# Reordered start of the first projection, split weight loads, regrouped matmuls, and attention with queries and keys projected in token order

A Trainium2 kernel in Tile, reviewed for correctness before it was run.

## The reference

~~~python
import jax
import jax.numpy as jnp
from jax import lax
import numpy as np
D_MODEL = 2048
BATCH = 1
SEQ = 256
DEPTH = 1
HGRN_HEAD_DIM = 128
HGRN_HEADS = D_MODEL // HGRN_HEAD_DIM
HGRN_WIDTH = HGRN_HEADS * HGRN_HEAD_DIM
HGRN_CHUNK = 32
ATTN_GROUPS = ((128, 1), (512, 4), (2048, 16))
ATTN_HEADS_PER_GROUP = 4
HEAD_DIM = 128
ATTN_QKV_WIDTH = len(ATTN_GROUPS) * 3 * ATTN_HEADS_PER_GROUP * HEAD_DIM
ATTN_OUT_WIDTH = ATTN_HEADS_PER_GROUP * HEAD_DIM
ROPE_THETA = 500000.0
ROPE_DIM = HEAD_DIM // 4
N_BRANCHES = 2
IN_COLS = 5 * HGRN_WIDTH + ATTN_QKV_WIDTH + N_BRANCHES * D_MODEL
D_FF = ((8 * D_MODEL // 3 + 255) // 256) * 256
DEEPNORM_ALPHA = (2.0 * DEPTH) ** 0.25
DEEPNORM_BETA = (8.0 * DEPTH) ** -0.25
LN_EPS = 1e-5
NEG_INF = -1e30
kernel_name = 'hybrid_hgrn2_dilated_attn_macaron_deepnorm'
def layer_norm(x, g, b):
    xf = x.astype(jnp.float32)
    mu = jnp.mean(xf, axis=-1, keepdims=True)
    var = jnp.mean(jnp.square(xf - mu), axis=-1, keepdims=True)
    return ((xf - mu) * lax.rsqrt(var + LN_EPS) * g + b).astype(x.dtype)
def swiglu(x, w_in, w_out):
    gate, up = jnp.split(x @ w_in, 2, axis=-1)
    return (jax.nn.silu(gate) * up) @ w_out
def partial_rope(t, pos):
    t = t.astype(jnp.float32)
    inv_freq = ROPE_THETA ** (-jnp.arange(0, ROPE_DIM, 2, dtype=jnp.float32) / ROPE_DIM)
    ang = pos.astype(jnp.float32)[:, None] * inv_freq
    cos = jnp.cos(ang)[None, :, None, None, :]
    sin = jnp.sin(ang)[None, :, None, None, :]
    t1, t2, rest = jnp.split(t, [ROPE_DIM // 2, ROPE_DIM], axis=-1)
    return jnp.concatenate([t1 * cos - t2 * sin, t2 * cos + t1 * sin, rest], axis=-1)
def dilated_window_attention(q, k, v, window, dilation):
    b_, s_, h_, dh = q.shape
    half = window // (2 * dilation)
    seg = s_ // dilation
    blk = half
    n_blk = -(-seg // blk)
    seg_p = n_blk * blk
    def to_residue(t):
        t = t.reshape(b_, seg, dilation, h_, dh).transpose(0, 2, 3, 1, 4)
        return jnp.pad(t, ((0, 0), (0, 0), (0, 0), (0, seg_p - seg), (0, 0)))
    def neighbours(t):
        t = jnp.pad(t, ((0, 0), (0, 0), (0, 0), (blk, blk), (0, 0)))
        t = t.reshape(b_, dilation, h_, n_blk + 2, blk, dh)
        return jnp.concatenate([t[:, :, :, :-2], t[:, :, :, 1:-1], t[:, :, :, 2:]], axis=4)
    qr = to_residue(q).reshape(b_, dilation, h_, n_blk, blk, dh)
    kr = neighbours(to_residue(k))
    vr = neighbours(to_residue(v))
    qi = jnp.arange(seg_p).reshape(n_blk, blk, 1)
    kj = (jnp.arange(n_blk)[:, None, None] - 1) * blk + jnp.arange(3 * blk)[None, None, :]
    valid = (jnp.abs(qi - kj) <= half) & (kj >= 0) & (kj < seg)
    s = jnp.einsum('brhnqe,brhnke->brhnqk', qr, kr).astype(jnp.float32) * (HEAD_DIM ** -0.5)
    s = jnp.where(valid, s, NEG_INF)
    m = jnp.max(s, axis=-1, keepdims=True)
    p = jnp.exp(s - m)
    denom = jnp.sum(p, axis=-1, keepdims=True)
    o = jnp.einsum('brhnqk,brhnke->brhnqe', p, vr.astype(jnp.float32)) / denom
    lse = (m + jnp.log(denom))[..., 0]
    o = o.reshape(b_, dilation, h_, seg_p, dh)[:, :, :, :seg]
    o = o.transpose(0, 3, 1, 2, 4).reshape(b_, s_, h_, dh)
    lse = lse.reshape(b_, dilation, h_, seg_p)[:, :, :, :seg]
    lse = lse.transpose(0, 3, 1, 2).reshape(b_, s_, h_)
    return o, lse
def dilated_attention_mixer(h_qkv):
    b_, s_, _ = h_qkv.shape
    qkv = h_qkv.reshape(b_, s_, len(ATTN_GROUPS), 3, ATTN_HEADS_PER_GROUP, HEAD_DIM)
    pos = jnp.arange(s_)
    q = partial_rope(qkv[:, :, :, 0], pos)
    k = partial_rope(qkv[:, :, :, 1], pos)
    v = qkv[:, :, :, 2]
    outs, lses = [], []
    for g, (window, dilation) in enumerate(ATTN_GROUPS):
        o_g, lse_g = dilated_window_attention(q[:, :, g], k[:, :, g], v[:, :, g], window, dilation)
        outs.append(o_g)
        lses.append(lse_g)
    w = jax.nn.softmax(jnp.stack(lses, axis=0), axis=0)
    o = jnp.sum(w[..., None] * jnp.stack(outs, axis=0), axis=0)
    return o.reshape(b_, s_, ATTN_OUT_WIDTH)
def hgrn2_chunk_scan(q, f, v):
    b_, s_, h_, dk = q.shape
    dv = v.shape[-1]
    n_chunks = s_ // HGRN_CHUNK
    def chunks(t):
        return t.reshape(b_, n_chunks, HGRN_CHUNK, h_, t.shape[-1]).transpose(0, 3, 1, 2, 4)
    qc, fc, vc = chunks(q), chunks(f), chunks(v)
    kc = 1.0 - fc
    cum = jnp.cumsum(jnp.log(fc), axis=3)
    cum_last = cum[:, :, :, -1:]
    q_dec = qc * jnp.exp(cum)
    k_dec = kc * jnp.exp(-cum)
    k_end = kc * jnp.exp(cum_last - cum)
    tril = jnp.tril(jnp.ones((HGRN_CHUNK, HGRN_CHUNK), dtype=bool))
    a = jnp.where(tril, jnp.einsum('bhncd,bhnsd->bhncs', q_dec, k_dec), 0.0)
    o_intra = jnp.einsum('bhncs,bhnsv->bhncv', a, vc)
    decay = jnp.exp(cum_last[:, :, :, 0])
    def step(state, inp):
        q_n, k_n, v_n, dec_n = inp
        o_n = jnp.einsum('bhcd,bhdv->bhcv', q_n, state)
        state = dec_n[..., None] * state + jnp.einsum('bhcd,bhcv->bhdv', k_n, v_n)
        return state, o_n
    xs = (jnp.moveaxis(q_dec, 2, 0), jnp.moveaxis(k_end, 2, 0),
          jnp.moveaxis(vc, 2, 0), jnp.moveaxis(decay, 2, 0))
    _, o_inter = lax.scan(step, jnp.zeros((b_, h_, dk, dv), jnp.float32), xs)
    o = o_intra + jnp.moveaxis(o_inter, 0, 2)
    return o.transpose(0, 2, 3, 1, 4).reshape(b_, s_, h_, dv)
def bidirectional_hgrn2(hq, hf_fwd, hf_bwd, hi, hog, lb_fwd, lb_bwd, layer, norm_g):
    b_, s_, _ = hq.shape
    def heads(t):
        return t.astype(jnp.float32).reshape(b_, s_, HGRN_HEADS, HGRN_HEAD_DIM)
    def forget(hf, lb_table):
        lb = jnp.cumsum(jax.nn.softmax(lb_table.astype(jnp.float32), axis=0), axis=0)[layer]
        return heads(lb + (1.0 - lb) * jax.nn.sigmoid(hf.astype(jnp.float32)))
    q = heads(jax.nn.silu(hq.astype(jnp.float32)))
    i = heads(hi)
    f_f = forget(hf_fwd, lb_fwd)
    f_b = forget(hf_bwd, lb_bwd)
    rev = lambda t: jnp.flip(t, axis=1)
    o = hgrn2_chunk_scan(q, f_f, i) + rev(hgrn2_chunk_scan(rev(q), rev(f_b), rev(i)))
    o = o * lax.rsqrt(jnp.mean(jnp.square(o), axis=-1, keepdims=True) + LN_EPS)
    return o.reshape(b_, s_, HGRN_WIDTH) * norm_g * jax.nn.silu(hog.astype(jnp.float32))
def hybrid_mixer(h, w_in, lb_fwd, lb_bwd, layer, hgrn_norm_g, w_a, w_b, w_out):
    proj = h @ w_in
    splits = np.cumsum([HGRN_WIDTH] * 5 + [ATTN_QKV_WIDTH]).tolist()
    hq, hf_fwd, hf_bwd, hi, hog, h_qkv, h_gate = jnp.split(proj, splits, axis=-1)
    y_a = bidirectional_hgrn2(hq, hf_fwd, hf_bwd, hi, hog, lb_fwd, lb_bwd, layer,
                              hgrn_norm_g).astype(h.dtype) @ w_a
    y_b = dilated_attention_mixer(h_qkv).astype(h.dtype) @ w_b
    g_a, g_b = jnp.split(jax.nn.sigmoid(h_gate), N_BRANCHES, axis=-1)
    return (g_a * y_a + g_b * y_b) @ w_out
def setup_inputs(seed: int = 0) -> dict:
    key = jax.random.key(seed)
    ks = jax.random.split(key, 18)
    def normal(k, shape):
        return jax.random.normal(k, shape, jnp.float32)
    def dense(k, shape, scale=1.0):
        return normal(k, shape) * (shape[-2] ** -0.5) * scale
    def gain(k, shape):
        return 1.0 + 0.02 * normal(k, shape)
    def bias(k, shape):
        return 0.02 * normal(k, shape)
    return {
        'x': normal(ks[0], (BATCH, SEQ, D_MODEL)),
        'ffn1_w_in': dense(ks[1], (DEPTH, D_MODEL, 2 * D_FF)),
        'ffn1_w_out': dense(ks[2], (DEPTH, D_FF, D_MODEL), DEEPNORM_BETA),
        'ln1_g': gain(ks[3], (DEPTH, D_MODEL)),
        'ln1_b': bias(ks[4], (DEPTH, D_MODEL)),
        'mix_w_in': dense(ks[5], (DEPTH, D_MODEL, IN_COLS)),
        'hgrn_lb_fwd': 0.1 * normal(ks[6], (DEPTH + 1, HGRN_WIDTH)),
        'hgrn_lb_bwd': 0.1 * normal(ks[7], (DEPTH + 1, HGRN_WIDTH)),
        'hgrn_norm_g': gain(ks[8], (DEPTH, HGRN_WIDTH)),
        'w_branch_a': dense(ks[9], (DEPTH, HGRN_WIDTH, D_MODEL), DEEPNORM_BETA),
        'w_branch_b': dense(ks[10], (DEPTH, ATTN_OUT_WIDTH, D_MODEL), DEEPNORM_BETA),
        'mix_w_out': dense(ks[11], (DEPTH, D_MODEL, D_MODEL), DEEPNORM_BETA),
        'ln2_g': gain(ks[12], (DEPTH, D_MODEL)),
        'ln2_b': bias(ks[13], (DEPTH, D_MODEL)),
        'ffn2_w_in': dense(ks[14], (DEPTH, D_MODEL, 2 * D_FF)),
        'ffn2_w_out': dense(ks[15], (DEPTH, D_FF, D_MODEL), DEEPNORM_BETA),
        'ln3_g': gain(ks[16], (DEPTH, D_MODEL)),
        'ln3_b': bias(ks[17], (DEPTH, D_MODEL)),
    }
def reference(x, ffn1_w_in, ffn1_w_out, ln1_g, ln1_b, mix_w_in, hgrn_lb_fwd, hgrn_lb_bwd,
              hgrn_norm_g, w_branch_a, w_branch_b, mix_w_out, ln2_g, ln2_b,
              ffn2_w_in, ffn2_w_out, ln3_g, ln3_b):
    h = x
    for layer in range(DEPTH):
        h = layer_norm(DEEPNORM_ALPHA * h + 0.5 * swiglu(h, ffn1_w_in[layer], ffn1_w_out[layer]),
                       ln1_g[layer], ln1_b[layer])
        mix = hybrid_mixer(h, mix_w_in[layer], hgrn_lb_fwd, hgrn_lb_bwd, layer, hgrn_norm_g[layer],
                           w_branch_a[layer], w_branch_b[layer], mix_w_out[layer])
        h = layer_norm(DEEPNORM_ALPHA * h + mix, ln2_g[layer], ln2_b[layer])
        h = layer_norm(DEEPNORM_ALPHA * h + 0.5 * swiglu(h, ffn2_w_in[layer], ffn2_w_out[layer]),
                       ln3_g[layer], ln3_b[layer])
    return h
_drawn_inputs = setup_inputs
def setup_inputs(seed=0):
    import zlib
    import numpy as np
    out = dict(_drawn_inputs(seed))
    spreads = {}
    factors = {'ln1_g': 2.894,
     'ln1_b': 2.676,
     'hgrn_lb_fwd': 8.0,
     'hgrn_lb_bwd': 8.0,
     'hgrn_norm_g': 84.319,
     'w_branch_b': 2.933,
     'ln2_g': 2.873,
     'ln2_b': 2.748,
     'ln3_g': 24.497,
     'ln3_b': 23.865}
    for name, (base, spread) in spreads.items():
        noise = np.random.default_rng([zlib.crc32(name.encode()), seed]).standard_normal(out[name].shape)
        drawn = base * np.exp(spread * noise) if base else spread * noise
        out[name] = jnp.asarray(drawn.astype(out[name].dtype))
    for name, factor in factors.items():
        out[name] = (out[name] * factor).astype(out[name].dtype)
    return out
~~~

## The kernel before

This version passed the check below.

Parts that the change does not touch are left out, as marked.

~~~python
from contextlib import ExitStack
from itertools import groupby
import numpy as np
import concourse.bass as bass
import concourse.tile as tile
from concourse import mybir
from concourse.masks import make_identity
from concourse._compat import with_exitstack
F32 = mybir.dt.float32
F32R = mybir.dt.float32r
I32 = mybir.dt.int32
AF = mybir.ActivationFunctionType
OP = mybir.AluOpType
PSUM = bass.MemoryType.PSUM
P = 128
SEQ = 256
NT = SEQ // P
D = 2048
KD = D // P
DFF = 5632
NHEAD = 16
HCHUNK = 32
GROUPS = 3
AHEADS = 4
QKV0 = 5 * D
GATE0 = QKV0 + GROUPS * 3 * AHEADS * P
ALPHA = 2.0 ** 0.25
EPS = 1e-5
SCALE = float(P) ** -0.5
RAW = 2048
HALF = RAW // 2
MAGIC = float(0x5F3759DF)
NOSYNC = mybir.DependencyInfo(mybir.DependencyClass.NoSync, mybir.DependencyReason.DATA)
def rows(x, k, t):
    return x[:, k, t * P:(t + 1) * P]
class Job:
    def __init__(self, w, row0, nk, c0, C, x, evac, pre=None, post=None, tpost=None, head=0, tail=0,
                 dims=False, lhs=rows, room=None, mid=None, hook=None):
        self.w, self.row0, self.nk, self.c0, self.C = w, row0, nk, c0, C
        self.x, self.evac, self.pre, self.post, self.tpost = x, evac, pre, post, tpost
        self.head, self.tail, self.dims, self.lhs = head, tail, dims, lhs
        self.room, self.mid, self.hook = room, mid, hook
    def steps(self):
        n = self.nk * self.C // RAW
        s = [[r] for r in range(n)]
        if self.head:
            s[:self.head] = [list(range(self.head))]
        if self.tail:
            s[-self.tail:] = [list(range(n - self.tail, n))]
        return s
@with_exitstack
def kernel_body(ctx, tc, x, ffn1_in, ffn1_out, ln1_g, ln1_b, mix_in, lb_fwd, lb_bwd,
# ... lines 53 to 58 left out
    const = ctx.enter_context(tc.tile_pool(name="const", bufs=1))
    wraw = ctx.enter_context(tc.tile_pool(name="wraw", bufs=3))
    wsp = ctx.enter_context(tc.tile_pool(name="wsp", bufs=4))
    big = ctx.enter_context(tc.tile_pool(name="big", bufs=1))
    small = ctx.enter_context(tc.tile_pool(name="small", bufs=2))
    psa = ctx.enter_context(tc.tile_pool(name="psa", bufs=6, space=PSUM))
    pst = ctx.enter_context(tc.tile_pool(name="pst", bufs=2, space=PSUM))
    ident = const.tile([P, P], F32, name="ident")
    make_identity(nc, ident)
    hmask = const.tile([P, 3, P], F32, name="hmask")
    lbw = const.tile([P, 2, NHEAD], F32, name="lbw")
    oml = const.tile([P, 2, NHEAD], F32, name="oml")
    ngT = const.tile([P, NHEAD], F32, name="ngT")
    acc = big.tile([P, NT, D], F32, name="acc")
    const.tile([P, 48], F32, name="fill")
    small.tile([P, 72], F32, name="fill", bufs=1)
    def new_x():
        hl = big.tile([P, KD, 2, SEQ], F32R, tag="xHL", name="xHL")
        return hl[:, :, 0], hl[:, :, 1], hl
    def tp_tile():
        return pst.tile([P, 512], F32, tag="tp", name="tp")
    def transpose4(srcs):
        ps = tp_tile()
        for i, s in enumerate(srcs):
            nc.tensor.transpose(out=ps[:, i * P:(i + 1) * P], in_=s, identity=ident)
        return ps
    def split(ps, H, L):
        nc.scalar.copy(out=H, in_=ps)
        nc.vector.tensor_sub(out=L, in0=ps, in1=H.bitcast(F32))
    def rsqrt(y, v, n):
        z = small.tile([P, n], F32, tag=f"rs{n}", name="rsz")
        nc.vector.tensor_scalar(y.bitcast(I32), v.bitcast(I32), 1, None, op0=OP.logical_shift_right)
        nc.vector.tensor_scalar(y.bitcast(I32), y.bitcast(I32), -1.0, MAGIC, op0=OP.mult, op1=OP.add)
        for i in range(3):
            if n == 1:
                nc.vector.scalar_tensor_tensor(z, y, v, y, op0=OP.mult, op1=OP.mult)
            else:
                nc.vector.tensor_mul(z, y, y)
                nc.vector.tensor_mul(z, z, v)
            if i < 2:
                nc.vector.scalar_tensor_tensor(y, z, -3.0 * 4.0 ** i, y, op0=OP.add, op1=OP.mult)
            else:
                nc.vector.tensor_scalar(z, z, -768.0, -1.0 / 8192.0, op0=OP.add, op1=OP.mult)
                return nc.vector.tensor_mul(y, y, z)
    fast, slow = [], []
    def step(q):
        try:
# ... lines 106 to 109 left out
    def pump(budget=2.6):
        while budget > 0 and (fast or slow):
            budget -= step(fast if fast else slow)
    def drain(q):
        while q:
            step(q)
    def load(job, r, parts=1):
        kk = RAW // job.C
        room = job.room(r) if job.room else None
        raw = wraw.tile([P, RAW], F32, tag="raw", name="raw")
        kp = kk // parts
        for q in range(0, kk, kp):
            r0 = (job.row0 + r * kk + q) * P
            nc.sync.dma_start(out=raw[:, q * job.C:(q + kp) * job.C].rearrange("p (k c) -> p k c", k=kp),
                              in_=job.w[r0:r0 + kp * P, job.c0:job.c0 + job.C].rearrange("(k p) c -> p k c", p=P))
        hl = []
        for h in range(2):
            if room:
                H, L = (a[:, h * HALF:(h + 1) * HALF] for a in room)
            else:
                H = wsp.tile([P, HALF], F32R, tag="wH", name="wH")
                L = wsp.tile([P, HALF], F32R, tag="wL", name="wL")
            s = raw[:, h * HALF:(h + 1) * HALF]
            both = nc.scalar.copy(out=H, in_=s), nc.vector.tensor_sub(out=L, in0=s, in1=H.bitcast(F32))
            if parts > 1:
                for ins in both:
                    tc.keep_in_program_order(ins)
            hl.append((H, L))
        return hl
    fences = []
    def fence(ins):
        es = ExitStack()
        es.enter_context(tc.issue_after(ins.ins))
        fences.append([es, 2])
    def run(jobs, prologue):
        chunks = [(j, r) for j in jobs for r in range(j.nk * j.C // RAW)]
        index = {c: i for i, c in enumerate(chunks)}
        loaded = {}
        def need(i):
            if i < len(chunks) and i not in loaded:
                loaded[i] = load(*chunks[i], parts=2 if i == 0 else 1)
        prologue(need)
        steps = [(job, rs) for job in jobs for rs in job.steps()]
        for n, (job, rs) in enumerate(steps):
            C, kk, nb = job.C, RAW // job.C, job.C // 512
            i0 = index[job, rs[0]]
            for i in range(i0, i0 + len(rs)):
                need(i)
            for i in range(len(steps[n + 1][1]) if n + 1 < len(steps) else 0):
                need(i0 + len(rs) + i)
            if rs[0] == 0:
                if job.pre:
                    job.pre()
                keys = range(4) if job.dims else [(t, j) for t in range(NT) for j in range(nb)]
                job.ps = {k: psa.tile([P, 512], F32, tag="acc", name="ps") for k in keys}
            xH, xL, *both = job.x()
            done = (rs[-1] + 1) * kk == job.nk
            def terms(rs=rs):
                for r in rs:
                    hl = loaded[index[job, r]]
                    for q in range(kk):
                        H, L = hl[q * 2 // kk]
                        k, o = r * kk + q, (q % (kk // 2)) * C
                        for n, (a, b) in enumerate(((xH, H), (xH, L), (xL, H))):
                            yield k, a, b, o, k == 0 and n == 0, k == job.nk - 1 and n == 2
            def mm(t, j, a, k, b, o, first, last):
                nc.tensor.matmul(out=job.ps[t, j], lhsT=job.lhs(a, k, t),
                                 rhs=b[:, o + j * 512:o + (j + 1) * 512], start=first, stop=last)
            def finish(t):
                for j in range(nb):
                    job.evac(t, j, job.ps[t, j])
                if job.tpost:
                    job.tpost(t)
            if job.dims:
                xHL = both[0].rearrange("p k l s -> p k (l s)")
                for pr in range(2):
                    for k, g in groupby(terms(), key=lambda v: v[0]):
                        (_, _, H, o, _, _), (_, _, L, _, _, _) = list(g)[:2]
                        for h in (2 * pr, 2 * pr + 1):
                            c = slice(o + h * P, o + (h + 1) * P)
                            nc.tensor.matmul(out=job.ps[h], lhsT=H[:, c], rhs=xHL[:, k], start=k == 0, stop=False)
                            nc.tensor.matmul(out=job.ps[h][:, 0:SEQ], lhsT=L[:, c], rhs=xH[:, k, :], start=False,
                                             stop=k == job.nk - 1)
                    if done:
                        job.evac(pr, [job.ps[2 * pr + h] for h in range(2)])
            elif len(rs) == 1:
                for k, g in groupby(terms(), key=lambda v: v[0]):
                    g = list(g)
                    for t in range(NT):
                        for k, a, b, o, first, last in g:
                            for j in range(nb):
                                mm(t, j, a, k, b, o, first, last)
                if done:
                    for t in range(NT):
                        finish(t)
            else:
                for t in range(NT):
                    for k, a, b, o, first, last in terms(rs[:-1] if done else rs):
                        for j in range(nb):
                            mm(t, j, a, k, b, o, first, last)
                    if done:
                        if t == NT - 1 and job.hook:
                            job.hook()
                        for j in range(nb):
                            for k, a, b, o, first, last in terms(rs[-1:]):
                                mm(t, j, a, k, b, o, first, last)
                            job.evac(t, j, job.ps[t, j])
                        if job.tpost:
                            job.tpost(t)
            for r in rs:
                del loaded[index[job, r]]
                loaded[index[job, r]] = None
            if done and job.post:
                job.post()
            if rs[0] == 0 and job.mid:
                job.mid()
            for f in fences[:]:
                f[1] -= 1
                if f[1] == 0:
                    f[0].close()
                    fences.remove(f)
            pump(2.6 * len(rs))
        for f in fences:
            f[0].close()
    def to_x(src, xo, t, c):
        ps = transpose4([src[:, i * P:(i + 1) * P] for i in range(4)])
        ts = slice(t * P, (t + 1) * P)
        split(ps.rearrange("p (k s) -> p k s", k=4), xo[0][:, 4 * c:4 * c + 4, ts], xo[1][:, 4 * c:4 * c + 4, ts])
    stats = {}
    def acc_stats(t, c):
        if t not in stats:
            stats[t] = small.tile([P, 4, 6], F32, tag=f"st{t}", name="st")
        nc.vector.bn_stats(stats[t][:, c, :], acc[:, t, c * 512:(c + 1) * 512])
    class LayerNorm:
        def __init__(self, gb, tmp, xo, dst=None, lead=False):
            self.gb, self.tmp, self.xo, self.dst, self.lead = gb, tmp, xo, dst, lead
            self.s, self.got, self.prev = {}, {}, None
        def begin(self, t):
            mv = small.tile([P, 2], F32, tag=f"mv{t}", name="mv")
            va = small.tile([P, 1], F32, tag=f"va{t}", name="va")
            rstd = small.tile([P, 1], F32, tag=f"rstd{t}", name="rstd")
# ... lines 251 to 254 left out
        def scale(self, t, c):
            cs, ts = slice(c * 512, (c + 1) * 512), slice(t * P, (t + 1) * P)
            mv, rstd = self.s[t]
            u = self.tmp.tile([P, 512], F32, tag="lnu", name="lnu", bufs=3 if self.dst is None else 6)
            one = nc.vector.scalar_tensor_tensor(u, acc[:, t, cs], mv[:, 0:1], self.gb[:, 0, cs],
                                                 op0=OP.subtract, op1=OP.mult)
            if self.prev and self.lead and self.dst is None:
                tc.add_manual_dep(one.ins, self.prev.ins.name, NOSYNC, reason="chunk by chunk")
# ... lines 263 to 271 left out
        def tile(self, t):
# ... lines 273 to 283 left out
            else:
                self.rest([(1, 0)] + [(tt, c) for c in range(1, 4) for tt in range(NT)])
        def first(self):
            for c in range(2 if self.dst is None else 4):
                self.got[c] = self.scale(0, c)
# ... lines 289 to 291 left out
    def load_gb(pool, g, b, tag="gb"):
        gb = pool.tile([P, 2, D], F32, tag=tag, name="gbt")
        tc.keep_in_program_order(nc.scalar.dma_start(out=gb[:, 0, :], in_=g.partition_broadcast(P)))
        tc.keep_in_program_order(nc.scalar.dma_start(out=gb[:, 1, :], in_=b.partition_broadcast(P)))
        return gb
    def ffn(w_in, w_out, cur, pool, before, tpost, post, hook):
        blocks = [(0, 512)] + [(c, 1024) for c in range(512, DFF, 1024)]
        jobs, outs = [], []
        for bi, (c0, C) in enumerate(blocks):
            st = {}
            def gate(t, j, ps, st=st, C=C):
                if "s" not in st:
                    st["s"] = pool().tile([P, NT, 1024], F32, tag="silu", name="silu", bufs=2)
# ... lines 305 to 310 left out
            def hid(st=st, C=C):
                st["H"] = pool().tile([P, 8, SEQ], F32R, tag="hH", name="hH", bufs=2)
                st["L"] = pool().tile([P, 8, SEQ], F32R, tag="hL", name="hL", bufs=2)
                def gen():
                    for c in range(C // 512):
                        for t in range(NT):
                            to_x(st["s"][:, t, c * 512:(c + 1) * 512], (st["H"], st["L"]), t, c)
                            yield 1.2
                fast.append(gen())
            def oevac(half, last):
                def f(t, j, ps):
                    a = acc[:, t, half * 1024 + j * 512:half * 1024 + (j + 1) * 512]
                    nc.vector.scalar_tensor_tensor(a, ps, 0.5, a, op0=OP.mult, op1=OP.add)
                    if last:
                        acc_stats(t, half * 2 + j)
                return f
            last = bi == len(blocks) - 1
            jobs.append(Job(w_in, 0, KD, c0, C, lambda: cur["x"], gate))
            jobs.append(Job(w_in, 0, KD, DFF + c0, C, lambda: cur["x"], up, post=hid))
            ob = [Job(w_out, c0 // P, C // P, h * 1024, 1024, lambda st=st: (st["H"], st["L"]), oevac(h, last),
                      pre=(lambda: drain(fast)) if h == 0 else None) for h in range(2)]
            outs.append(ob)
            if bi > 0:
                jobs += outs[bi - 1]
        outs[-2][0].pre = lambda pre=outs[-2][0].pre: (pre(), before())
        jobs += outs[-1]
        def room(r):
            if r < 2:
                return None
            return [pool().tile([P, RAW], F32R, tag=("early", "silu")[r - 2], name="early", bufs=2) for _ in range(2)]
        jobs[0].head = 2
        last = jobs[-1]
        last.tail, last.room, last.tpost, last.post, last.hook = 4, room, tpost, post, hook
        return jobs
    cur = {}
    stacks = []
    def open_pool(name, bufs=1):
        es = ExitStack()
        stacks.append(es)
        return es.enter_context(tc.tile_pool(name=name, bufs=bufs))
    def close_pool(n=1):
        for _ in range(n):
            stacks.pop().close()
    cur["x"] = new_x()
    pl = {}
    pl["ffn"] = open_pool("ffn1")
    vecs = pl["ffn"].tile([P, P], F32, name="vecs")
    def prologue(need):
        def get(c):
            for t in range(NT):
                nc.sync.dma_start(out=acc[:, t, c * 512:(c + 1) * 512],
                                  in_=x[t * P:(t + 1) * P, c * 512:(c + 1) * 512])
        def put(c):
            for t in range(NT):
                to_x(acc[:, t, c * 512:(c + 1) * 512], cur["x"], t, c)
        warm = small.tile([P, 1], F32, name="warm")
        nc.vector.memset(warm, 0.0)
        nc.scalar.activation(out=warm, in_=warm, func=AF.Sigmoid)
        get(0)
        put(0)
        need(0)
        get(1)
        put(1)
        need(1)
        get(2)
        put(2)
        get(3)
        put(3)
        def rest():
            for c in range(4):
                for t in range(NT):
                    a = acc[:, t, c * 512:(c + 1) * 512]
                    nc.scalar.mul(a, a, ALPHA)
                yield 0.3
            tc.keep_in_program_order(nc.scalar.dma_start(out=hmask, in_=hmask_d))
            nc.vector.memset(vecs, 0.0)
            for i, v in enumerate((lb_fwd[0], lb_fwd[1], lb_bwd[0], lb_bwd[1], norm_g[0])):
                tc.keep_in_program_order(nc.scalar.dma_start(out=vecs[i * 16:(i + 1) * 16, :],
                                                             in_=v.rearrange("(h d) -> h d", d=P)))
            yield 0.3
            lower_bounds()
        fast.append(rest())
    def lower_bounds():
        ps = transpose4([vecs])
        e = const.tile([P, 2, 2, NHEAD], F32, name="lbe")
        m = const.tile([P, 2, NHEAD], F32, name="lbm")
# ... lines 397 to 409 left out
    def ln1_tile(t):
        if t == 0:
            ln[1].xo = new_x()
        ln[1].tile(t)
    def ln1():
        cur["x"] = ln[1].xo
    def ln1_mid():
        close_pool()
        pl["oA"] = open_pool("oA")
        pl["h"] = open_pool("hgrn")
        hgrn_setup()
    jobs = ffn(ffn1_in, ffn1_out, cur, lambda: pl["ffn"], ln1_before, ln1_tile, ln1, lambda: ln[1].first())
    hs = {}
    def hgrn_setup():
        p = pl["h"]
        hs["oA"] = pl["oA"].tile([P, NHEAD, NT, P], F32, tag="oA", name="oA")
        hs["ss"] = p.tile([P, NHEAD, NT], F32, name="ss")
        hs["rs"] = p.tile([P, NHEAD, NT], F32, name="rs")
        hs["d1s"] = p.tile([P, 512], F32, name="d1s")
        hs["d1e"] = p.tile([P, 512], F32, name="d1e")
        nc.gpsimd.memset(hs["d1s"], 0.0)
        nc.gpsimd.memset(hs["d1e"], 0.0)
        hs["F"] = [p.tile([P, NT, P], F32, name=f"F{i}") for i in range(2)]
        hs["B"] = [p.tile([P, NT, P], F32, name=f"B{i}") for i in range(2)]
# ... lines 434 to 436 left out
    def hgrn_stage(g, kind, st):
        def evac_v(t, j, ps):
            if "v" not in st:
                st["v"] = pl["h"].tile([P, NT, 512], F32, tag="v", name="v", bufs=2)
            nc.scalar.copy(out=st["v"][:, t, :], in_=ps)
        def evac(pr, ps):
            a = st[kind, pr] = pl["h"].tile([P, 2 * SEQ], F32, tag="d" + kind, name="dT", bufs=3)
            for h in range(2):
                nc.scalar.copy(out=a[:, h * SEQ:(h + 1) * SEQ], in_=ps[h][:, SEQ:])
                nc.vector.tensor_add(a[:, h * SEQ:(h + 1) * SEQ], a[:, h * SEQ:(h + 1) * SEQ], ps[h][:, 0:SEQ])
            if kind == "q":
                s = pl["h"].tile([P, 512], F32, tag="hogs", name="qs", bufs=2)
# ... lines 449 to 451 left out
            nc.scalar.activation(out=a, in_=a, func=AF.Sigmoid)
            d = 0 if kind == "f" else 1
            for h in range(2):
                hd = 4 * g + 2 * pr + h
                ah = a[:, h * SEQ:(h + 1) * SEQ]
                nc.scalar.activation(out=ah, in_=ah, func=AF.Identity, scale=oml[:, d, hd:hd + 1],
                                     bias=lbw[:, d, hd:hd + 1])
        def post():
            for pr in range(2):
                slow.append(hgrn_pair(g, pr, st))
            if g % 2 == 1:
                slow.append(hgrn_rs(g // 2))
        return (evac_v if kind == "v" else evac), (post if kind == "b" else None)
    def hgrn_pair(g, pr, st):
        p = pl["h"]
        mul = nc.vector.tensor_mul
        def t512(name, n=512):
            return p.tile([P, n], F32, tag="w" + name, name="w" + name)
# ... lines 470 to 475 left out
        def flat(ap, t, b, f):
            if t is None:
                return ap.rearrange("p (g b f u) -> p g b f u", b=2, f=2, u=HCHUNK)[:, :, b, f, :]
            return v6(ap)[:, :, t, b, f, :]
        def block(ap, t, b):
            return v6(ap)[:, :, t, b].rearrange("p h f u -> p h (f u)")
        q = st["q", pr]
        f = {0: st["f", pr], 1: st["b", pr]}
        d1s, d1e = hs["d1s"], hs["d1e"]
        K1, Q1, KC, QC = t512("k1"), t512("q1"), t512("kc"), t512("qc")
# ... lines 486 to 517 left out
        for d in range(2):
            nr, fr = (0, 1) if d == 0 else (1, 0)
            bk, bq = nr, fr
            T = inc[d].rearrange("p (c u) -> p c u", u=HCHUNK)[:, :, 31:32] if d == 0 else c32(inc[d])[:, :, 0:1]
# ... lines 522 to 532 left out
            TT = t512("tt", 4)
# ... lines 534 to 544 left out
            yield 1.2
        def tok(ap, h, t):
            return ap[:, h * SEQ + t * P:h * SEQ + (t + 1) * P]
        ATd = {}
        for h in range(2):
# ... lines 550 to 558 left out
            F, B = hs["F"][h], hs["B"][h]
# ... lines 560 to 565 left out
            ATd[h] = p.tile([P, NT, P], F32, tag="atd", name="atd", bufs=2)
# ... lines 567 to 573 left out
        ATo = p.tile([P, 2, 2, P], F32, tag="ato", name="ato")
# ... lines 575 to 577 left out
        for h in range(2):
# ... lines 579 to 581 left out
            for t in range(NT):
# ... lines 583 to 585 left out
                nc.tensor.matmul(out=o, lhsT=ATo[:, h, 1 - t, :], rhs=v[:, 1 - t, hl * P:(hl + 1) * P],
                                 start=False, stop=True)
        hd = 4 * g + 2 * pr
        nc.scalar.copy(out=hs["oA"][:, hd:hd + 2].rearrange("p h t c -> p (h t c)"), in_=po)
        sq = p.tile([P, P], F32, tag="sq", name="sq")
        for h in range(2):
# ... lines 592 to 595 left out
    def hgrn_rs(i):
        hsl = slice(8 * i, 8 * i + 8)
        a = small.tile([P, 16], F32, tag="rsv", name="rsv")
        nc.vector.tensor_scalar(a, hs["ss"][:, hsl, :].rearrange("p h t -> p (h t)"), 1.0 / P, EPS,
# ... lines 600 to 602 left out
    for g in range(4):
        st = {}
        for kind, col in (("v", 3 * D), ("q", 0), ("f", D), ("b", 2 * D)):
            ev, po = hgrn_stage(g, kind, st)
            jobs.append(Job(mix_in, 0, KD, col + g * 512, 512, lambda: cur["x"], ev, post=po, dims=kind != "v",
                            **(dict(head=2, mid=ln1_mid) if g == 0 and kind == "v" else {})))
    def hog_evac(blk):
        def evac(t, j, ps):
            if t == 0 and j == 0 and blk == 1:
                drain(fast)
                drain(slow)
            p = pl["h"]
            s = p.tile([P, 512], F32, tag="hogs", name="hogs", bufs=2)
# ... lines 616 to 623 left out
    def hog_post():
# ... lines 625 to 628 left out
        hs["amask"] = p.tile([P, NT, 512], F32, name="amask")
        hs["rope"] = p.tile([P, NT, 2, P], F32, name="rope")
        nc.scalar.dma_start(out=hs["amask"], in_=amask_d)
        nc.scalar.dma_start(out=hs["rope"], in_=rope_d)
        for kind in "qk":
            hs["T" + kind] = p.tile([P, GROUPS, AHEADS, SEQ], F32, name=f"aT{kind}")
        hs["av"] = p.tile([P, NT, GROUPS, 512], F32, name="av")
        hs["oB"] = (pl["m2"].tile([P, AHEADS, SEQ], F32R, name="oBH"),
                    pl["m2"].tile([P, AHEADS, SEQ], F32R, name="oBL"))
        def gen():
            oA = hs["oA"]
            for h2 in range(NHEAD // 2):
                ps = transpose4([oA[:, 2 * h2 + h, t, :] for h in range(2) for t in range(NT)])
                for h in range(2):
                    hd = 2 * h2 + h
                    nc.scalar.activation(out=oA[:, hd].rearrange("p t c -> p (t c)"),
                                         in_=ps[:, h * SEQ:(h + 1) * SEQ], func=AF.Copy,
                                         scale=ngT[:, hd:hd + 1])
                yield 0.3
        fast.append(gen())
    for blk in range(2):
        jobs.append(Job(mix_in, 0, KD, 4 * D + blk * 1024, 1024, lambda: cur["x"], hog_evac(blk),
                        post=hog_post if blk == 1 else None))
    def parity(x, k, t):
        return x[:, k, t::NT]
    def qkv_evac(c0):
        def evac(t, j, ps):
            idx = c0 // 512 + j
            g, kind = idx // 3, "qkv"[idx % 3]
            p = pl["att"]
            if kind == "v":
                nc.scalar.copy(out=hs["av"][:, t, g, :], in_=ps)
                return
            s = p.tile([P, 512], F32, tag="ast", name="ast", bufs=3)
            nc.scalar.copy(out=s, in_=ps)
            def gen():
                sv = s.rearrange("p (h d) -> p h d", h=AHEADS)
                cs = hs["rope"][:, t, 0, :].rearrange("p (h d) -> p h d", h=AHEADS)
                sn = hs["rope"][:, t, 1, :].rearrange("p (h d) -> p h d", h=AHEADS)
                a = p.tile([P, AHEADS, 32], F32, tag="ra", name="ra")
                b = p.tile([P, AHEADS, 32], F32, tag="rb", name="rb")
                nc.vector.tensor_mul(a, sv[:, :, 0:32], cs)
                nc.vector.tensor_mul(b[:, :, 0:16], sv[:, :, 16:32], sn[:, :, 0:16])
                nc.vector.tensor_mul(b[:, :, 16:32], sv[:, :, 0:16], sn[:, :, 16:32])
                nc.vector.tensor_add(sv[:, :, 0:32], a, b)
                yield 0.7
                ps2 = transpose4([s[:, h * P:(h + 1) * P] for h in range(AHEADS)])
                nc.scalar.copy(out=hs["T" + kind][:, g, :, t * P:(t + 1) * P],
                               in_=ps2.rearrange("p (h s) -> p h s", h=AHEADS))
                yield 0.3
            fast.append(gen())
        return evac
    for c0 in range(0, 4608, 1024):
        jobs.append(Job(mix_in, 0, KD, QKV0 + c0, min(1024, 4608 - c0), lambda: cur["x"], qkv_evac(c0),
                        post=(lambda: slow.append(attention())) if c0 == 4096 else None, lhs=parity))
    def attention():
        p = pl["att"]
        for t in range(NT):
            ts = slice(t * P, (t + 1) * P)
            ob = p.tile([P, 512], F32, tag="ob", name="ob", bufs=1)
            pend = None
            def finish(h, pt, m):
                po = tp_tile()
                for i, (g, kt) in enumerate(((0, 0), (0, 1), (1, t), (2, t))):
                    nc.tensor.matmul(out=po[:, 0:P], lhsT=pt[:, i * P:(i + 1) * P],
                                     rhs=hs["av"][:, kt, g, h * P:(h + 1) * P], start=(i == 0), stop=(i == 3))
                nc.scalar.activation(out=ob[:, h * P:(h + 1) * P], in_=po[:, 0:P], func=AF.Copy, scale=m[:, 3:4])
            for h in range(AHEADS):
                ps = tp_tile()
                for g, c0, keys in ((0, 0, slice(0, SEQ)), (1, 256, ts), (2, 384, ts)):
                    n = keys.stop - keys.start
                    nc.tensor.matmul(out=ps[:, c0:c0 + n], lhsT=hs["Tq"][:, g, h, ts], rhs=hs["Tk"][:, g, h, keys],
                                     start=True, stop=True)
                s = p.tile([P, 512], F32, tag="as", name="as", bufs=2)
                m = small.tile([P, 4], F32, tag="am", name="am", bufs=3)
# ... lines 704 to 711 left out
                pt = p.tile([P, 512], F32, tag="apt", name="apt", bufs=2)
                pp = transpose4([s[:, i * P:(i + 1) * P] for i in range(4)])
                nc.scalar.copy(out=pt, in_=pp)
                pend = (h, pt, m)
                yield 0.3
            finish(*pend)
            yield 0.3
            ps = transpose4([ob[:, h * P:(h + 1) * P] for h in range(AHEADS)])
            split(ps.rearrange("p (k s) -> p k s", k=AHEADS), hs["oB"][0][:, :, t::NT], hs["oB"][1][:, :, t::NT])
            yield 0.6
    def gate_evac(key, blk):
        def evac(t, j, ps):
            if key not in hs:
                pool = "m2" if key == "ga" else "m3"
                hs[key] = pl[pool].tile([P, NT, D], F32, tag=key, name=key)
            c = blk * 1024 + j * 512
            nc.scalar.activation(out=hs[key][:, t, c:c + 512], in_=ps, func=AF.Sigmoid)
        return evac
    def att_done():
        drain(fast)
        drain(slow)
        close_pool()
        pl["m3"] = open_pool("m3")
        hs["z"] = pl["m3"].tile([P, NT, D], F32, tag="z", name="z")
    for key, col in (("ga", 0), ("gb", D)):
        for blk in range(2):
            jobs.append(Job(mix_in, 0, KD, GATE0 + col + blk * 1024, 1024, lambda: cur["x"], gate_evac(key, blk),
                            post=att_done if (key, blk) == ("ga", 1) else None))
    def split_oA():
        hs["oT"] = H, L, _ = new_x()
        src = hs["oA"].rearrange("p h t c -> p h (t c)")
        for c in range(4):
            cs = slice(c * 4, (c + 1) * 4)
            nc.scalar.copy(out=H[:, cs], in_=src[:, cs])
            nc.vector.tensor_sub(out=L[:, cs], in0=src[:, cs], in1=H[:, cs].bitcast(F32))
    def yb_evac(blk):
# ... lines 748 to 758 left out
    def z_split(blk):
        def post():
            if blk == 0:
                hs["zH"] = pl["oA"].tile([P, KD, SEQ], F32R, tag="oA", name="zH")
                hs["zL"] = pl["m3"].tile([P, KD, SEQ], F32R, name="zL")
# ... lines 764 to 768 left out
            if blk == 0:
                fast.append(gen())
            else:
                for _ in gen():
                    pass
                hs["gbt2"] = load_gb(pl["m3"], ln2_g[0], ln2_b[0], tag="gb")
        return post
    for blk in range(2):
        jobs.append(Job(w_b, 0, AHEADS, blk * 1024, 1024, lambda: hs["oB"], yb_evac(blk),
                        pre=split_oA if blk == 0 else None))
    for blk in range(2):
        jobs.append(Job(w_a, 0, KD, blk * 1024, 1024, lambda: hs["oT"], ya_evac(blk), post=z_split(blk)))
    def mo_evac(blk):
        def evac(t, j, ps):
# ... lines 783 to 786 left out
    def ln2_tile(t):
        if t == 0:
            ln[2] = LayerNorm(hs["gbt2"], pl["m3"], new_x(), lead=True)
        ln[2].tile(t)
    def ln2():
        cur["x"] = ln[2].xo
    def ln2_room(r):
# ... lines 794 to 796 left out
        a = pl[pool].tile([P, 2, RAW], F32R, tag=tag, name="early")
# ... lines 798 to 801 left out
    for blk in range(2):
        jobs.append(Job(mix_out, 0, KD, blk * 1024, 1024, lambda: (hs["zH"], hs["zL"]), mo_evac(blk),
                        tpost=ln2_tile if blk == 1 else None, post=ln2 if blk == 1 else None, tail=4 * blk,
                        room=ln2_room if blk == 1 else None, hook=lambda: ln[2].first()))
    def ln3_before():
        ln[3] = LayerNorm(load_gb(pl["ffn"], ln3_g[0], ln3_b[0]), pl["ffn"], None, out, lead=True)
    ffn2 = ffn(ffn2_in, ffn2_out, cur, lambda: pl["ffn"], ln3_before, lambda t: ln[3].tile(t), close_pool,
               lambda: ln[3].first())
    ffn2[0].mid = ln2_mid
    jobs += ffn2
    run(jobs, prologue)
_INS = ['x', 'ffn1_w_in', 'ffn1_w_out', 'ln1_g', 'ln1_b', 'mix_w_in', 'hgrn_lb_fwd', 'hgrn_lb_bwd',
        'hgrn_norm_g', 'w_branch_a', 'w_branch_b', 'mix_w_out', 'ln2_g', 'ln2_b', 'ffn2_w_in',
        'ffn2_w_out', 'ln3_g', 'ln3_b']
def _constants():
    i = np.arange(P)
    same = (i[:, None] // HCHUNK) == (i[None, :] // HCHUNK)
    pair = ((i[:, None] // 64) == (i[None, :] // 64)) & ~same
    hmask = np.stack([same & (i[:, None] <= i[None, :]), same & (i[:, None] >= i[None, :]), pair], axis=1)
    pos = np.arange(SEQ)
    perm = np.concatenate([pos[t::NT] for t in range(NT)])
    tok = perm.reshape(NT, P)
    am = []
    for t in range(NT):
        rows_ = []
        for (window, dil), keys in zip(((128, 1), (512, 4), (2048, 16)), (perm, tok[t], tok[t])):
            d = np.abs(tok[t][:, None] - keys[None, :])
            rows_.append((d % dil == 0) & (d // dil <= window // (2 * dil)))
        am.append(np.where(np.concatenate(rows_, axis=1), 0.0, -1e30))
    am = np.stack(am, axis=1).astype(np.float32)
    inv = np.float32(500000.0) ** (-np.arange(0, 32, 2, dtype=np.float32) / np.float32(32))
    ang = perm.astype(np.float32)[:, None] * inv.astype(np.float32)
    c, s = np.cos(ang), np.sin(ang)
    cs = np.tile(np.concatenate([c, c], axis=1), (1, AHEADS))
    sn = np.tile(np.concatenate([-s, s], axis=1), (1, AHEADS))
    rope = np.stack([cs, sn], axis=1).astype(np.float32).reshape(NT, P, 2, P).transpose(1, 0, 2, 3)
    return {"hmask": np.ascontiguousarray(hmask.astype(np.float32)), "amask": np.ascontiguousarray(am),
            "rope": np.ascontiguousarray(rope)}
def kernel(**inputs):
    import concourse.bacc as _bacc
    from concourse.bass_utils import run_bass_kernel_spmd as _run
    nc = _bacc.Bacc("TRN2", target_bir_lowering=False, num_devices=1)
    arrays, args = {}, []
    feed = {n: inputs[n] for n in _INS}
    feed.update(_constants())
    for name, a in feed.items():
        a = np.ascontiguousarray(a)
        arrays[f"in_{name}"] = a
        args.append(nc.dram_tensor(f"in_{name}", a.shape, mybir.dt.from_np(a.dtype), kind="ExternalInput").ap())
    args.append(nc.dram_tensor("out_0", (1, SEQ, D), F32, kind="ExternalOutput").ap())
# ... lines 852 to 856 left out
~~~

## The change

The change shortens the start of the kernel. The first weight chunks and pieces of x are loaded in alternation, PE is warmed with identity transposes, and scheduling edges hold later x transposes behind the first matmuls so that PE does not wait on late loads. The per-head jobs run, for each pair of heads, all high-part matmuls of a step before the low-part ones. In attention, queries, keys and the first group's values are projected in plain token order, the even/odd split moves into the copy after the transpose, and the mask and rope tables follow the new order.

~~~diff
--- before.py
+++ after.py
@@ -30,17 +30,17 @@
 RAW = 2048
 HALF = RAW // 2
 MAGIC = float(0x5F3759DF)
 NOSYNC = mybir.DependencyInfo(mybir.DependencyClass.NoSync, mybir.DependencyReason.DATA)
-def rows(x, k, t):
+def rows(x, k, t, j):
     return x[:, k, t * P:(t + 1) * P]
 class Job:
     def __init__(self, w, row0, nk, c0, C, x, evac, pre=None, post=None, tpost=None, head=0, tail=0,
-                 dims=False, lhs=rows, room=None, mid=None, hook=None):
+                 dims=False, lhs=rows, room=None, mid=None, hook=None, by=1):
         self.w, self.row0, self.nk, self.c0, self.C = w, row0, nk, c0, C
         self.x, self.evac, self.pre, self.post, self.tpost = x, evac, pre, post, tpost
         self.head, self.tail, self.dims, self.lhs = head, tail, dims, lhs
-        self.room, self.mid, self.hook = room, mid, hook
+        self.room, self.mid, self.hook, self.by = room, mid, hook, by
     def steps(self):
         n = self.nk * self.C // RAW
         s = [[r] for r in range(n)]
         if self.head:
@@ -76,12 +76,13 @@
         hl = big.tile([P, KD, 2, SEQ], F32R, tag="xHL", name="xHL")
         return hl[:, :, 0], hl[:, :, 1], hl
     def tp_tile():
         return pst.tile([P, 512], F32, tag="tp", name="tp")
+    turned = []
     def transpose4(srcs):
         ps = tp_tile()
-        for i, s in enumerate(srcs):
-            nc.tensor.transpose(out=ps[:, i * P:(i + 1) * P], in_=s, identity=ident)
+        turned[:] = [nc.tensor.transpose(out=ps[:, i * P:(i + 1) * P], in_=s, identity=ident)
+                     for i, s in enumerate(srcs)]
         return ps
     def split(ps, H, L):
         nc.scalar.copy(out=H, in_=ps)
         nc.vector.tensor_sub(out=L, in0=ps, in1=H.bitcast(F32))
@@ -112,43 +113,51 @@
             budget -= step(fast if fast else slow)
     def drain(q):
         while q:
             step(q)
-    def load(job, r, parts=1):
+    def load(job, r, parts=1, between=None, behind=None):
         kk = RAW // job.C
         room = job.room(r) if job.room else None
         raw = wraw.tile([P, RAW], F32, tag="raw", name="raw")
         kp = kk // parts
         for q in range(0, kk, kp):
             r0 = (job.row0 + r * kk + q) * P
             nc.sync.dma_start(out=raw[:, q * job.C:(q + kp) * job.C].rearrange("p (k c) -> p k c", k=kp),
                               in_=job.w[r0:r0 + kp * P, job.c0:job.c0 + job.C].rearrange("(k p) c -> p k c", p=P))
+            if between and q == 0:
+                between()
         hl = []
         for h in range(2):
             if room:
                 H, L = (a[:, h * HALF:(h + 1) * HALF] for a in room)
             else:
                 H = wsp.tile([P, HALF], F32R, tag="wH", name="wH")
                 L = wsp.tile([P, HALF], F32R, tag="wL", name="wL")
             s = raw[:, h * HALF:(h + 1) * HALF]
-            both = nc.scalar.copy(out=H, in_=s), nc.vector.tensor_sub(out=L, in0=s, in1=H.bitcast(F32))
-            if parts > 1:
-                for ins in both:
-                    tc.keep_in_program_order(ins)
+            n = HALF // parts
+            if behind and h == 1:
+                behind()
+            for a in range(0, HALF, n):
+                c = slice(a, a + n)
+                both = nc.scalar.copy(out=H[:, c], in_=s[:, c]), nc.vector.tensor_sub(out=L[:, c], in0=s[:, c],
+                                                                                     in1=H[:, c].bitcast(F32))
+                if parts > 1:
+                    for ins in both:
+                        tc.keep_in_program_order(ins)
             hl.append((H, L))
         return hl
-    fences = []
+    fences, firsts = [], []
     def fence(ins):
         es = ExitStack()
         es.enter_context(tc.issue_after(ins.ins))
         fences.append([es, 2])
     def run(jobs, prologue):
         chunks = [(j, r) for j in jobs for r in range(j.nk * j.C // RAW)]
         index = {c: i for i, c in enumerate(chunks)}
         loaded = {}
-        def need(i):
+        def need(i, **kw):
             if i < len(chunks) and i not in loaded:
-                loaded[i] = load(*chunks[i], parts=2 if i == 0 else 1)
+                loaded[i] = load(*chunks[i], **kw)
         prologue(need)
         steps = [(job, rs) for job in jobs for rs in job.steps()]
         for n, (job, rs) in enumerate(steps):
             C, kk, nb = job.C, RAW // job.C, job.C // 512
@@ -172,29 +181,31 @@
                         k, o = r * kk + q, (q % (kk // 2)) * C
                         for n, (a, b) in enumerate(((xH, H), (xH, L), (xL, H))):
                             yield k, a, b, o, k == 0 and n == 0, k == job.nk - 1 and n == 2
             def mm(t, j, a, k, b, o, first, last):
-                nc.tensor.matmul(out=job.ps[t, j], lhsT=job.lhs(a, k, t),
-                                 rhs=b[:, o + j * 512:o + (j + 1) * 512], start=first, stop=last)
+                one = nc.tensor.matmul(out=job.ps[t, j], lhsT=job.lhs(a, k, t, j),
+                                       rhs=b[:, o + j * 512:o + (j + 1) * 512], start=first, stop=last)
+                if n == 0:
+                    firsts.append(one)
             def finish(t):
                 for j in range(nb):
                     job.evac(t, j, job.ps[t, j])
                 if job.tpost:
                     job.tpost(t)
             if job.dims:
                 xHL = both[0].rearrange("p k l s -> p k (l s)")
                 for pr in range(2):
-                    for k, g in groupby(terms(), key=lambda v: v[0]):
-                        (_, _, H, o, _, _), (_, _, L, _, _, _) = list(g)[:2]
-                        for h in (2 * pr, 2 * pr + 1):
-                            c = slice(o + h * P, o + (h + 1) * P)
-                            nc.tensor.matmul(out=job.ps[h], lhsT=H[:, c], rhs=xHL[:, k], start=k == 0, stop=False)
-                            nc.tensor.matmul(out=job.ps[h][:, 0:SEQ], lhsT=L[:, c], rhs=xH[:, k, :], start=False,
-                                             stop=k == job.nk - 1)
+                    halves = [(k, w, o, n % 3) for n, (k, _, w, o, _, _) in enumerate(terms())]
+                    for part, cols in ((0, 2 * SEQ), (1, SEQ)):
+                        for k, w, o, _ in (v for v in halves if v[3] == part):
+                            for h in (2 * pr, 2 * pr + 1):
+                                nc.tensor.matmul(out=job.ps[h][:, 0:cols], lhsT=w[:, o + h * P:o + (h + 1) * P],
+                                                 rhs=xHL[:, k, 0:cols], start=k == 0 and part == 0,
+                                                 stop=k == job.nk - 1 and part == 1)
                     if done:
                         job.evac(pr, [job.ps[2 * pr + h] for h in range(2)])
             elif len(rs) == 1:
-                for k, g in groupby(terms(), key=lambda v: v[0]):
+                for _, g in groupby(terms(), key=lambda v: v[0] // job.by):
                     g = list(g)
                     for t in range(NT):
                         for k, a, b, o, first, last in g:
                             for j in range(nb):
@@ -355,28 +366,35 @@
     pl = {}
     pl["ffn"] = open_pool("ffn1")
     vecs = pl["ffn"].tile([P, P], F32, name="vecs")
     def prologue(need):
-        def get(c):
-            for t in range(NT):
+        def get(c, ts=range(NT)):
+            for t in ts:
                 nc.sync.dma_start(out=acc[:, t, c * 512:(c + 1) * 512],
                                   in_=x[t * P:(t + 1) * P, c * 512:(c + 1) * 512])
-        def put(c):
-            for t in range(NT):
+        later = {}
+        def put(c, ts=range(NT)):
+            for t in ts:
                 to_x(acc[:, t, c * 512:(c + 1) * 512], cur["x"], t, c)
+                later[c, t] = turned[:]
+        def more():
+            need(2, parts=2, between=lambda: get(3), behind=lambda: put(2))
+            put(3)
+            for c, t, i in ((0, 1, 0), (1, 0, 17), (1, 1, 17), (2, 0, 23), (2, 1, 23), (3, 0, 23), (3, 1, 23)):
+                for a in later[c, t]:
+                    tc.add_manual_dep(a.ins, firsts[i].ins.name, NOSYNC, reason="its load is behind the weights'")
         warm = small.tile([P, 1], F32, name="warm")
         nc.vector.memset(warm, 0.0)
         nc.scalar.activation(out=warm, in_=warm, func=AF.Sigmoid)
-        get(0)
-        put(0)
-        need(0)
-        get(1)
-        put(1)
-        need(1)
+        get(0, [0])
+        for _ in range(4):
+            transpose4([ident] * 4)
+        put(0, [0])
+        transpose4([ident] * 4)
+        need(0, parts=2, between=lambda: get(0, [1]), behind=lambda: put(0, [1]))
+        need(1, parts=2, between=lambda: get(1), behind=lambda: put(1))
         get(2)
-        put(2)
-        get(3)
-        put(3)
+        jobs[0].mid = more
         def rest():
             for c in range(4):
                 for t in range(NT):
                     a = acc[:, t, c * 512:(c + 1) * 512]
@@ -418,8 +436,9 @@
         pl["oA"] = open_pool("oA")
         pl["h"] = open_pool("hgrn")
         hgrn_setup()
     jobs = ffn(ffn1_in, ffn1_out, cur, lambda: pl["ffn"], ln1_before, ln1_tile, ln1, lambda: ln[1].first())
+    jobs[0].head, jobs[0].by = 0, 2
     hs = {}
     def hgrn_setup():
         p = pl["h"]
         hs["oA"] = pl["oA"].tile([P, NHEAD, NT, P], F32, tag="oA", name="oA")
@@ -648,10 +667,13 @@
         fast.append(gen())
     for blk in range(2):
         jobs.append(Job(mix_in, 0, KD, 4 * D + blk * 1024, 1024, lambda: cur["x"], hog_evac(blk),
                         post=hog_post if blk == 1 else None))
-    def parity(x, k, t):
-        return x[:, k, t::NT]
+    def apart(c0):
+        def lhs(x, k, t, j):
+            idx = c0 // 512 + j
+            return x[:, k, t::NT] if idx % 3 == 2 and idx > 2 else rows(x, k, t, j)
+        return lhs
     def qkv_evac(c0):
         def evac(t, j, ps):
             idx = c0 // 512 + j
             g, kind = idx // 3, "qkv"[idx % 3]
@@ -672,16 +694,22 @@
                 nc.vector.tensor_mul(b[:, :, 16:32], sv[:, :, 0:16], sn[:, :, 16:32])
                 nc.vector.tensor_add(sv[:, :, 0:32], a, b)
                 yield 0.7
                 ps2 = transpose4([s[:, h * P:(h + 1) * P] for h in range(AHEADS)])
-                nc.scalar.copy(out=hs["T" + kind][:, g, :, t * P:(t + 1) * P],
-                               in_=ps2.rearrange("p (h s) -> p h s", h=AHEADS))
+                T = hs["T" + kind]
+                if kind == "k" and g == 0:
+                    nc.scalar.copy(out=T[:, g, :, t * P:(t + 1) * P], in_=ps2.rearrange("p (h s) -> p h s", h=AHEADS))
+                else:
+                    n = P // NT
+                    Tv = T.rearrange("p g h (e s) -> p g h e s", e=NT)
+                    nc.scalar.copy(out=Tv[:, g, :, :, t * n:(t + 1) * n],
+                                   in_=ps2.rearrange("p (h s e) -> p h e s", h=AHEADS, e=NT))
                 yield 0.3
             fast.append(gen())
         return evac
     for c0 in range(0, 4608, 1024):
         jobs.append(Job(mix_in, 0, KD, QKV0 + c0, min(1024, 4608 - c0), lambda: cur["x"], qkv_evac(c0),
-                        post=(lambda: slow.append(attention())) if c0 == 4096 else None, lhs=parity))
+                        post=(lambda: slow.append(attention())) if c0 == 4096 else None, lhs=apart(c0)))
     def attention():
         p = pl["att"]
         for t in range(NT):
             ts = slice(t * P, (t + 1) * P)
@@ -823,15 +851,15 @@
     tok = perm.reshape(NT, P)
     am = []
     for t in range(NT):
         rows_ = []
-        for (window, dil), keys in zip(((128, 1), (512, 4), (2048, 16)), (perm, tok[t], tok[t])):
+        for (window, dil), keys in zip(((128, 1), (512, 4), (2048, 16)), (pos, tok[t], tok[t])):
             d = np.abs(tok[t][:, None] - keys[None, :])
             rows_.append((d % dil == 0) & (d // dil <= window // (2 * dil)))
         am.append(np.where(np.concatenate(rows_, axis=1), 0.0, -1e30))
     am = np.stack(am, axis=1).astype(np.float32)
     inv = np.float32(500000.0) ** (-np.arange(0, 32, 2, dtype=np.float32) / np.float32(32))
-    ang = perm.astype(np.float32)[:, None] * inv.astype(np.float32)
+    ang = pos.astype(np.float32)[:, None] * inv.astype(np.float32)
     c, s = np.cos(ang), np.sin(ang)
     cs = np.tile(np.concatenate([c, c], axis=1), (1, AHEADS))
     sn = np.tile(np.concatenate([-s, s], axis=1), (1, AHEADS))
     rope = np.stack([cs, sn], axis=1).astype(np.float32).reshape(NT, P, 2, P).transpose(1, 0, 2, 3)
~~~

## The check

The check is the build for the chip, then a run in the instruction-level simulator with its race detector on. The run must end, and the outputs must be finite and agree with the reference within bounds. The ways it can end:

A. it passes
B. a data race: two accesses to the same memory (SBUF, PSUM or DRAM) that nothing orders, a PSUM bank conflict among them
C. a semaphore race: a wait that different increments can meet, or an increment or clear that is not ordered with a wait and can change what the wait sees
D. deadlock or hang: instructions wait on each other for ever, whether the build finds the cycle, the simulator stops, or the run times out
E. NaN or inf turns up in an output or on the way
F. wrong values: finite, but they differ from the reference by more than the check allows
G. a read of memory that was never written or still holds another tile's data, or an access out of bounds
H. the build refuses the kernel: no space, an operand or instruction that the hardware rules do not allow, or a check of the builder such as low-precision accumulation
I. the chip stops the program with an error

## The review, before the run

**Scheduling edges in the prologue (least trusted).** `tc.add_manual_dep(a.ins, firsts[i].ins.name, NOSYNC, ...)` makes transposes wait for matmuls traced after them, so a cycle must be ruled out. Job 0 has C=512, nb=1 and `by = 2`, so step 0 makes 24 matmuls:
- 0–5 are t=0, k=0,1.
- 6–11 are t=1, k=0,1.
- 12–17 are t=0, k=2,3.
- 18–23 are t=1, k=2,3.

Index 23 therefore exists. `more` runs as `mid`, after those calls, and every `later[c, t]` key is set by then.

- `(0, 1, 0)`: matmul 0 reads `xH[:, 0, 0:128]` and the first half of weight chunk 0. Those copies are traced before `behind()`, which fires only at `h == 1`. The x(0,1) writes start at element 128 of the xHL row, so even a bounding-range overlap test adds no edge to matmul 0.
- `(1, t, 17)`: matmul 17 needs x(0,0) and chunk 0's second half, traced before `put(1)`. The put(1) writes start at element 2048, and matmul 17 reads below that.
- `(2|3, t, 23)`: these puts are traced after step 0.

Suppose `keep_in_program_order` fixes whole ACT and DVE streams. The order is then c0h0, x(0,1), c0h1, c1h0, x(1,·), c1h1, c2h0, x(2,·), c2h1. Each waits only on earlier entries or on matmuls fed by them, so there is no cycle. Both ends of every manual edge are on PE, so NoSync is enough.

**Slots.**
- `tp` has two. Identity fills have no reader and free at once; each x tile frees after its copy and subtract.
- `wH`/`wL` have four: chunks 0 and 1 fill them. Chunk 2 is loaded in `more`, after step 0's matmuls, and its halves wait on matmuls 11 and 23.
- `raw` has three: chunks 0, 1, 2. Chunk 3 comes in step 2.
- `acc` PSUM: job 0 takes two of six.

**Reads before writes.** Step s reads k = 4s..4s+3, which is x chunk s. Chunks 0 and 1 are put in the prologue, 2 and 3 in `more`. The scaling `nc.scalar.mul(a, a, ALPHA)` is reached through `pump`, which follows `mid`, so x is transposed unscaled.

**Split loads.** With parts=2, column slices 0:512 and 512:1024 cover HALF. With parts=1 the slice is the whole half, `room` included.

**dims regrouping.** `terms()` yields (xH,H), (xH,L), (xL,H). `n % 3` selects H for part 0 with 512 columns and L for part 1 with 256. `start` fires once per bank, at k=0 of part 0. `stop` is at k=15 of part 1, the last write to the bank as before. Only summation order changes. The comprehension's `n` does not disturb the step index that `mm` reads.

**Attention order.** `apart` uses strided rows only for idx 5 and 8, the values of groups 1 and 2. Value block 2 stays natural, which matches `av[:, kt, 0]` against columns 0:256 and the mask keys `pos`. For q, and for k of groups 1 and 2, local token 2s+e of tile t lands at e*128 + t*64 + s, which is exactly `tok[e]`. Key group 0 stays natural. Rope uses `pos`, and all q and k tiles are natural. Outputs still go to `t::NT`. The copy has three free dimensions on each side.

**Signatures.** `rows` and the `apart` function both take `j`, and `by=1` reproduces the old grouping. ffn2 keeps head=2.

**Remaining doubt.** The builder must accept an edge to a later-traced instruction. Since the edges are drawn at compile time over a graph without cycles, this should hold.

Chances: A 0.82, B 0.02, C 0.01, D 0.06, E 0.01, F 0.03, G 0.02, H 0.03, I 0.00.

Forecast: A

## The result

The version passed the check. It also gave the right result on a Trainium2 chip.

## Why

The run shows that the version builds, ends and agrees with the reference, in the simulator and on a chip. No run leaves a part out, so each reason below rests on reading the printed code.

**Edges that point forward.** The transposes of x(0,1), x(1,0) and x(1,1) are traced in the prologue and made to follow matmuls traced later, in step 0. Such an edge is safe only if the named matmul needs nothing those transposes produce.
- With `jobs[0].head, jobs[0].by = 0, 2`, step 0 covers chunk 0 alone. `groupby(terms(), key=lambda v: v[0] // job.by)` orders its 24 matmuls as 0–5 (t=0, k=0,1), 6–11 (t=1, k=0,1), 12–17 (t=0, k=2,3) and 18–23 (t=1, k=2,3).
- Matmul 0 reads x(0,0) and the first half of chunk 0. Matmul 17 reads x(0,0) and chunk 0's second half. Neither reads what its waiting transposes feed.
- x(2,·) and x(3,·) are put inside `more`, after step 0, so their edges to matmul 23 point backward.

Two slips would have broken this condition (not run).
- Index 6 in place of 0 for x(0,1): matmul 6 reads `x[:, k, t * P:(t + 1) * P]` at t=1, which comes from those very transposes.
- `head` left at 2: step 0 would cover chunks 0 and 1 with all of t=0 first. Matmul 17 would then be t=0, k=5, which reads x(1,0), while x(1,0)'s transposes wait for matmul 17.

**Order against the copies.** `behind()` fires at `h == 1`, so the first half's copies are traced before the late x piece. If the copies run in code order, chunk 0's first half never stands behind x(0,1), and chunk 0's second half stands behind x(0,1), which waits for no matmul but matmul 0. The chain ends.

**Unscaled x.** `rest()` multiplies `acc` by `ALPHA` and is first reached through `pump`, which follows `job.mid()` in the same step. `more` therefore issues `get(3)`, `put(2)` and `put(3)` first. With `pump` ahead of `mid` (not run), chunk 2 would be transposed already scaled, and the scaling of chunk 3 would read bytes not yet loaded.

**Slots.** Chunks 0 and 1 fill the four `wH` and four `wL` slots. Chunk 2's first half waits for matmul 11 and its second half for matmul 23. Both are traced before `need(2, ...)`. The three `raw` slots hold chunks 0 to 2.

**Regrouped dims jobs.** Part 0 writes 512 columns and part 1 adds to columns 0:256. `start=k == 0 and part == 0` fires once per bank, on a matmul that covers the whole bank. Had it dropped `part == 0`, the L matmul at k=0 would have cleared the bank's bits and overwritten the H sum in columns 0:256; the Trainium skill's PSUM page describes this rule.

**Attention order.** A natural tile's token 2s+e goes to column e·128 + t·64 + s, which holds token 128t + 2s + e of `tok[e]`. Group 0's keys and values stay natural, and the mask's keys became `pos`. Groups 1 and 2 take values through `x[:, k, t::NT]` at idx 5 and 8. The rope table became `pos` because every q and k tile now arrives natural. Leaving `perm` in the mask or the rope table would have given finite, wrong values (not run).

**Not settled.** The exact reach of `keep_in_program_order` is not shown. Whether the new order saves time is not shown either.

## On a chip

The check judges values and ordering and shows no time; here the chip run also gave the right result, but the speed gain stays open. TensorE's page in the Trainium skill says that transposes do not count as PE activity in the same way for the clock gate, so nothing shown proves that the identity transposes warm PE.

## The review in hindsight

The forecast was right. The deciding step was the count of step 0's 24 matmuls under `by = 2`, and the check that matmuls 0 and 17 read only x(0,0) and chunk 0. That rules out a cycle through the data that those matmuls read; the order of the copies and the slots had to be checked as well.

The review also tested the harsher assumption that all ACT and DVE copies keep code order, and the chain still ended. The doubt it left, "The builder must accept an edge to a later-traced instruction", is settled by the run.

It listed `head=0` only through its effect. It did not say that the edge indices depend on that value: with `head` at 2, matmul 17 would read x(1,0). The attention arithmetic, from token 2s+e to column e·128 + t·64 + s, was worked out and, with the checks of values, mask and rope table, closed the wrong-order case in attention.

## What to carry to other kernels

When a scheduling edge makes an earlier instruction wait for one traced later, list what the later one reads and confirm that nothing behind the waiter feeds it; count the index under the actual loop grouping. When a token permutation moves to another stage, follow one token through queries, keys, values, mask, position table and output, and check each table against the order its tile now has. When the matmuls of one accumulation group, or of groups open at once in the same bank and 32-partition quadrant, are regrouped, check that `start` still fires once per bank and quadrant among them, on the first of them issued to that bank and quadrant.
